# Three-branch attention layer with window, top-k and memory heads, prompt and decode

A Trainium2 kernel in raw Bass, and a series of changes to it. Each change is traced through the code, then its result is given.

The kernel projects memory and tokens, runs attention over the prompt and over the sampled tokens, and then applies the output projection, handing data between stages through HBM scratch. In `attend`, the tensor engine makes scores and value products in PSUM, the vector engine adds biases and picks the top 256 keys by bisection followed by an eight-way maximum, and the scalar engine handles the activation work. Most vector instructions in the selection go through `link`, which increments `step` on completion and waits for that count. Semaphores order the engines; the `Tally` objects turn a group, a tile and a step into the count to wait for. `attend_sampled` first transposes cached keys for eight sequences through the buffers `nat` and `nat2`, which are refilled in each pass of a loop.

## The inputs

The reference program's inputs, by name, type and shape:

~~~text
x_prompt: float32 [1, 4096, 1024]
x_sample: float32 [8, 8, 1024]
mem_prompt: float32 [1, 256, 1024]
cache_win_k: float32 [1, 8, 1024, 2, 64]
cache_win_v: float32 [1, 8, 1024, 2, 64]
cache_dsa_k: float32 [1, 80, 128, 2, 64]
cache_dsa_v: float32 [1, 80, 128, 2, 64]
cache_idx_k: float32 [1, 80, 128, 64]
cache_mem_k: float32 [1, 8, 256, 4, 64]
cache_mem_v: float32 [1, 8, 256, 4, 64]
page_table: int32 [8, 8]
g_in: float32 [1, 1024]
w_in: float32 [1, 1024, 3144]
w_out: float32 [1, 1024, 1024]
g_mem: float32 [1, 1024]
w_mem_kv: float32 [1, 1024, 512]
g_final: float32 [1024]
~~~

## The kernel

This version passes the check below. Parts that the changes do not touch are left out, as marked.

~~~python
from contextlib import ExitStack
import numpy as np
import concourse.bass as bass
from concourse import mybir
F32 = mybir.dt.float32
BF16 = mybir.dt.bfloat16
U16 = mybir.dt.uint16
I32 = mybir.dt.int32
ALU = mybir.AluOpType
ACT = mybir.ActivationFunctionType
AX = mybir.AxisListType
P = 128
D = 1024
SEQ = 4096
NT = SEQ // P
NSEQ = 8
TDEC = 8
NDEC = NSEQ * TDEC
PAST = 1024
PAGE = 128
PAGES = PAST // PAGE
HD = 64
MEM = 256
EPS = 1e-6
TOPK = 256
KD = D // P
SCALE = HD ** -0.5
IDX_SCALE = HD ** -0.5 * 8 ** -0.5
NEG = -1.0e30
FAR = -3.0e38
AQ, AK, AV, AG, BQ, BK, BV, IQ, IK, IW, BG, CQ, CG, ZW = (
    0, 384, 512, 640, 1024, 1408, 1536, 1664, 2176, 2240, 2248, 2632, 2888, 3144)
ZCHUNKS = [(c, min(512, ZW - c)) for c in range(0, ZW, 512)]
NZ = len(ZCHUNKS)
T_IQ, T_AQ, T_BQ, T_CQ, T_AK, T_BK, T_IK, T_N = 0, 4, 7, 10, 12, 13, 14, 15
TW = T_N * P
ROT = 16
WINDOW = 2048
PATTERNS = ((128, 1), (512, 4), (2048, 16))
def project_memory(nc, ins, outs, scr):
    with ExitStack() as ctx:
        def sb(name, shape, dt=F32):
            return ctx.enter_context(nc.sbuf_tensor("m_" + name, shape, dt))
        def sem(name):
            return ctx.enter_context(nc.semaphore("m_" + name))
# ... lines 46 to 54 left out
        tr = [ctx.enter_context(nc.psum_tensor(f"m_tr{i}", [P, 4, P], F32)) for i in range(4)]
        zp = [ctx.enter_context(nc.psum_tensor(f"m_zp{i}", [P, 512], F32)) for i in range(2)]
        kp = [ctx.enter_context(nc.psum_tensor(f"m_kp{i}", [P, 2, P], F32)) for i in range(2)]
# ... lines 58 to 63 left out
        def _(sp):
            sp.dma_start(x[:, :, :], ins["mem_prompt"].rearrange("(t p) d -> p t d", p=P)).then_inc(loaded, 16)
            sp.dma_start(ident[:, :], ins["ident"]).then_inc(loaded, 16)
            sp.dma_start(w[:, :, :], ins["w_mem_kv"].rearrange("(k p) n -> p k n", p=P)).then_inc(loaded, 16)
            sp.dma_start(g[:, :], ins["g_mem"].rearrange("(k p) -> p k", p=P),
                         allow_slow_non_contiguous=True).then_inc(loaded, 16)
            for t in range(2):
                sp.wait_ge(z_done, t + 1)
                sp.dma_start(outs["mem_k"][t * P:(t + 1) * P, :], z[:, t, 0:256]).then_inc(stored, 16)
                sp.dma_start(outs["mem_v"][t * P:(t + 1) * P, :], z[:, t, 256:512]).then_inc(stored, 16)
            sp.wait_ge(kT_ready, 2)
            sp.dma_start(scr["mem_kT"], mT[:, :, :, :].rearrange("p h t n -> p (h t n)"))\
                .then_inc(stored, 16)
            sp.wait_ge(stored, 5 * 16)
        @block.scalar
        def _(act):
            act.wait_ge(loaded, 64)
            for t in range(2):
                act.activation(junk[:, t, :], x[:, t, :], ACT.Square, accum_out=ssq[:, t:t + 1]).then_inc(squared, 1)
            act.wait_ge(mean_done, 1)
            act.activation(sd[:, :], ms[:, :], ACT.Sqrt).then_inc(root_done, 1)
            act.wait_ge(rstd_done, 1)
            for t in range(2):
                act.wait_ge(z_ready, t + 1)
                act.activation(z[:, t, :], zp[t][:, :], ACT.Copy, scale=rstd[:, t:t + 1]).then_inc(z_done, 1)
        @block.vector
        def _(dve):
            dve.wait_ge(loaded, 64)
            for k in range(KD):
                dve.tensor_scalar(w[:, k, :], w[:, k, :], g[:, k:k + 1], None, ALU.mult).then_inc(w_scaled, 1)
            dve.wait_ge(squared, 2)
            dve.tensor_scalar(ms[:, :], ssq[:, :], 1.0 / D, EPS, ALU.mult, ALU.add).then_inc(mean_done, 1)
            dve.wait_ge(root_done, 1)
            dve.reciprocal(rstd[:, :], sd[:, :]).then_inc(rstd_done, 1)
            for t in range(2):
                for h in range(2):
                    dve.wait_ge(x_turned, 2 * t + h + 1)
                    dve.tensor_copy(xT[:, t, 4 * h:4 * h + 4, :], tr[2 * t + h][:, :, :]).then_inc(xT_ready, 1)
            for t in range(2):
                dve.wait_ge(k_turned, t + 1)
                dve.tensor_copy(mT[:, :, t, :], kp[t][:, :, :]).then_inc(kT_ready, 1)
        @block.tensor
        def _(pe):
            pe.wait_ge(loaded, 64)
            for t in range(2):
                for k in range(KD):
                    mm = pe.transpose(tr[2 * t + k // 4][:, k % 4, :], x[:, t, k * P:(k + 1) * P], ident[:, :])
                    if k % 4 == 3:
                        mm.then_inc(x_turned, 1)
            pe.wait_ge(w_scaled, KD)
            for t in range(2):
                pe.wait_ge(xT_ready, 2 * t + 2)
                for k in range(KD):
                    mm = pe.matmul(zp[t][:, :], xT[:, t, k, :], w[:, k, :], start=(k == 0), stop=(k == KD - 1))
                mm.then_inc(z_ready, 1)
            for t in range(2):
                pe.wait_ge(z_done, t + 1)
                for h in range(2):
                    mm = pe.transpose(kp[t][:, h, :], z[:, t, h * P:(h + 1) * P], ident[:, :])
                mm.then_inc(k_turned, 1)
def project_tokens(nc, ins, outs, scr):
    NLAST = NT // 2
    with ExitStack() as ctx:
        def sb(name, shape, dt=F32):
            return ctx.enter_context(nc.sbuf_tensor("t_" + name, shape, dt))
        def sem(name):
            return ctx.enter_context(nc.semaphore("t_" + name))
# ... lines 131 to 145 left out
        xp = [ctx.enter_context(nc.psum_tensor(f"t_xp{i}", [P, 4, P], F32)) for i in range(2)]
        zp = [ctx.enter_context(nc.psum_tensor(f"t_zp{i}", [P, 512], F32)) for i in range(2)]
        tp = [ctx.enter_context(nc.psum_tensor(f"t_tp{i}", [P, 4, P], F32)) for i in range(2)]
# ... lines 149 to 166 left out
            def load(u, p, t, sample=False):
                src = ins["x_sample"] if sample else ins["x_prompt"][bass.ts(t, P), :]
                rows = NDEC if sample else P
                sp.dma_start(x[0:rows, p, :], src).then_inc(x_in[p], 16)
# ... lines 171 to 278 left out
            def recip(u, p):
                dve.wait_ge(root_done, 2 * u + p + 1)
                dve.reciprocal(rstd[:, p:p + 1], sd[:, p:p + 1]).then_inc(rstd_done, 1)
# ... lines 282 to 303 left out
                    def cut(v, a, b):
                        return v[:, :, :, a:b] if pair else v[:, :, a:b]
# ... lines 306 to 362 left out
        def _(pe):
# ... lines 364 to 384 left out
            def tile(u, p, prev=None, ahead=None, start=False, prev_start=False):
                pe.wait_ge(xT_ready, 2 * (2 * u + p) + 2)
                for c, (a, n) in enumerate(ZCHUNKS):
# ... lines 388 to 396 left out
                    mm.then_inc(z_ready, 1)
            pe.wait_ge(const_in, 48)
            turn_x(0, 0, start=True)
            pe.wait_ge(w_scaled, KD)
# ... lines 401 to 408 left out
    def __init__(self, sem, credit, per, tiles):
        self.sem, self.credit, self.per = sem, credit, per
        self.base = [credit + sum(p * n for p, n in zip(per[:g], tiles[:g])) for g in range(len(per))]
    def at(self, g, j, k):
        if isinstance(j, int):
            return self.base[g] + j * self.per[g] + k
        return j * self.per[g] + (self.base[g] + k)
# ... lines 416 to 423 left out
def spans(lo, hi):
    return [(c, min(512, hi - c)) for c in range(lo, hi, 512)]
# ... lines 426 to 438 left out
            self.heads += [Attend("B", h, b_chunks) for h in order]
        self.n_idx = 8 * len(self.b_chunks)
        self.first = [0]
        for a in self.heads:
            self.first.append(self.first[-1] + len(a.chunks))
        self.n_att = self.first[-1]
        self.n_a = sum(len(a.chunks) for a in self.heads if a.kind == "A")
        self.s_all = self.n_idx + self.n_att
ROUNDS = 24
LINKS = 6 + 3 * ROUNDS + 17
def attend(nc, tag, R, nseq, groups, io):
    tiles = [g.tiles for g in groups]
    W = max([g.width for g in groups] + [512])
    SW = max(sum(w for _, w in a.chunks) for g in groups for a in g.heads)
    topk = any(g.b_chunks for g in groups)
    lastw = io["causal_width"]
    ptw = R if nseq == 1 else nseq * (R // nseq * (nseq + 1))
    with ExitStack() as ctx:
        def sb(name, shape, dt=F32):
            return ctx.enter_context(nc.sbuf_tensor(f"{tag}_{name}", shape, dt))
        def tally(name, credit, per):
            return Tally(ctx.enter_context(nc.semaphore(f"{tag}_{name}")), credit, [per(g) for g in groups], tiles)
        io["open"](ctx, sb)
        ident, q_sb = io["ident"], io["q"]
        S = sb("S", [R, 2, SW])
        PT = sb("PT", [P, 2, 4, ptw])
# ... lines 465 to 471 left out
        if topk:
            X = sb("X", [R, W])
            relu = sb("relu", [R, 4, 512])
            Y = sb("Y", [R, W])
            GE = Y[:, :].bitcast(BF16)[:, 0:W]
            GT = Y[:, :].bitcast(BF16)[:, W:2 * W]
# ... lines 478 to 485 left out
        SC = [ctx.enter_context(nc.psum_tensor(f"{tag}_SC{i}", [P, 512], F32)) for i in range(4)]
        TP = [ctx.enter_context(nc.psum_tensor(f"{tag}_TP{i}", [P, 4, R], F32)) for i in range(2)]
        OP = [ctx.enter_context(nc.psum_tensor(f"{tag}_OP{i}", [P, 512], F32)) for i in range(2)]
# ... lines 489 to 503 left out
        ac_in = tally("ac_in", 16, lambda g: 32)
        b_in = tally("b_in", 16, lambda g: 16)
        bias_in = tally("bias_in", 16, lambda g: 16)
        causal_in = tally("causal_in", 16, lambda g: 16)
        iw_in = tally("iw_in", 16, lambda g: 16)
        o_stored = tally("o_stored", 16, lambda g: 16)
        const_in = ctx.enter_context(nc.semaphore(f"{tag}_const_in"))
        keys_in = [ctx.enter_context(nc.semaphore(f"{tag}_keys_in{g}")) for g in range(len(groups))]
        set_up = ctx.enter_context(nc.semaphore(f"{tag}_set_up"))
        passed = ctx.enter_context(nc.semaphore(f"{tag}_passed"))
        sp_passed = ctx.enter_context(nc.semaphore(f"{tag}_sp_passed"))
        copied = ctx.enter_context(nc.semaphore(f"{tag}_copied"))
        sems = dict(s_ready=s_ready, s_biased=s_biased, idx_added=idx_added, step=step, q_in=q_in, ac_in=ac_in,
                    b_in=b_in, bias_in=bias_in, causal_in=causal_in, iw_in=iw_in, o_stored=o_stored, o_out=o_out,
                    const_in=const_in, keys_in=keys_in, copied=copied, sp_passed=sp_passed)
        block = ctx.enter_context(nc.Block())
        def wait(eng, t, g, j, k):
            eng.wait_ge(t.sem, t.at(g, j, k))
        def over_tiles(eng, g, body):
            if groups[g].tiles == 1:
                body(g, 0)
            else:
                with eng.Fori(0, groups[g].tiles) as j:
                    body(g, j)
        @block.gpsimd
        def _(pool):
            for t in (s_ready, relu_ready, idx_added, s_biased, max_ready, exp_done, p_turned, pT_ready, pv_done,
                      inv_ready, o_out, step, q_in, ac_in, b_in, bias_in, causal_in, iw_in, o_stored):
                pool.sem_inc(t.sem, t.credit)
            pool.memset(zero_bias[:, :], 0.0).then_inc(set_up, 1)
            if nseq > 1:
                pool.memset(PT[:, :, :, :], 0.0).then_inc(set_up, 1)
            else:
                pool.sem_inc(set_up, 1)
        @block.sync
        def _(sp):
            if topk:
                sp.dma_start(pow2[:, :], io["pow2"][0:R, :]).then_inc(const_in, 16)
                sp.dma_start(ranks[:, :], io["ranks"][0:R, :]).then_inc(const_in, 16)
            else:
                sp.sem_inc(const_in, 32)
            io["sync"](sp, sems, o_sb)
        @block.tensor
        def _(pe):
            def bank_free(g, j, n):
                G = groups[g]
# ... lines 550 to 561 left out
            def head_scores(g, j, a):
                G = groups[g]
                A = G.heads[a]
# ... lines 565 to 572 left out
            def values(g, j, a, i):
                G = groups[g]
                A = G.heads[a]
# ... lines 576 to 588 left out
            def head_values(g, j, a):
                G = groups[g]
                A = G.heads[a]
# ... lines 592 to 603 left out
            def tile(g, j):
                G = groups[g]
# ... lines 606 to 613 left out
                for a in range(len(G.heads)):
                    if a + 1 < len(G.heads):
                        head_scores(g, j, a + 1)
                    head_values(g, j, a)
            pe.wait_ge(const_in, io["n_const"])
            pe.wait_ge(set_up, io["n_set_up"])
            for g in range(len(groups)):
                if io["n_keys"]:
                    pe.wait_ge(keys_in[g], io["n_keys"])
                over_tiles(pe, g, tile)
        @block.scalar
        def _(act):
            def head(g, j, a):
                G = groups[g]
                A = G.heads[a]
# ... lines 629 to 643 left out
            def out(g, j, a):
                A = groups[g].heads[a]
# ... lines 646 to 651 left out
            def tile(g, j):
                G = groups[g]
# ... lines 654 to 666 left out
        def _(dve):
            def c(i):
                return col[:, i:i + 1]
            RMIN, RMAX, RANGE, MID, MARGIN, CNT, STEP, HI, LO, KTH, RK, FEW, MANY, T1, CUT, C2, REST, FLOOR, BIG = range(19)
            def head(g, j, a):
                G = groups[g]
                A = G.heads[a]
                base = A.chunks[0][0]
                if a == 0:
                    wait(dve, bias_in, g, j, 16)
                for i, (c0, w) in enumerate(A.chunks):
                    n = G.first[a] + i
                    if i == 0:
                        wait(dve, p_turned, g, j, G.first[a - 1] if a >= 2 else 0)
                    wait(dve, s_ready, g, j, G.n_idx + n + 1)
                    dve.sem_inc(passed, 1)
                    bias = {"A": io["biasA"], "B": biasB if topk else None, "C": zero_bias}[A.kind]
                    dve.tensor_tensor_reduce(S[:, a % 2, c0 - base:c0 - base + w], SC[(G.n_idx + n) % 4][0:R, 0:w],
                                             bias[:, c0 - base:c0 - base + w], SCALE, FAR, ALU.add, ALU.max,
                                             mc[:, a % 2, i:i + 1]).then_inc(s_biased.sem, 1)
                wait(dve, s_biased, g, j, G.first[a + 1])
                k = len(A.chunks)
                dve.tensor_scalar(mjunk[:, a % 2, 0:k], mc[:, a % 2, 0:k], -1.0, None, ALU.mult, ALU.min,
                                  accum_out=negm[:, a % 2:a % 2 + 1]).then_inc(max_ready.sem, 1)
            def inverse(g, j, a):
                wait(dve, exp_done, g, j, a + 1)
                if a >= 2:
                    wait(dve, o_out, g, j, a - 1)
                else:
                    wait(dve, o_out, g, j, 0)
                dve.reciprocal(linv[:, a % 2:a % 2 + 1], lsum[:, a % 2:a % 2 + 1]).then_inc(inv_ready.sem, 1)
            def tile(g, j):
                G = groups[g]
                nb, L = len(G.b_chunks), G.width
                lk = [0]
                def link(ins):
                    lk[0] += 1
                    ins.then_inc(step.sem, 1)
                    wait(dve, step, g, j, lk[0])
                def index_scores():
                    wait(dve, iw_in, g, j, 16)
                    for n in range(G.n_idx):
# ... lines 709 to 711 left out
                        wait(dve, relu_ready, g, j, n + 1)
                        if h == 0:
                            dve.tensor_scalar(x, r, io["iw"][:, 0:1], None, ALU.mult).then_inc(idx_added.sem, 1)
                        else:
                            wait(dve, idx_added, g, j, n - nb + 1)
                            dve.scalar_tensor_tensor(x, r, io["iw"][:, h:h + 1], x, ALU.mult, ALU.add)\
                                .then_inc(idx_added.sem, 1)
                    wait(dve, idx_added, g, j, G.n_idx)
                def bracket():
                    link(dve.tensor_reduce(c(RMIN), X[:, 0:L], AX.X, ALU.min))
                    wait(dve, causal_in, g, j, 16)
                    link(dve.tensor_tensor(X[:, L - lastw:L], X[:, L - lastw:L], io["causal"], ALU.add))
                    link(dve.tensor_reduce(c(RMAX), X[:, 0:L], AX.X, ALU.max))
                    link(dve.tensor_tensor(c(RANGE), c(RMAX), c(RMIN), ALU.subtract))
                    dve.tensor_scalar(wtab[:, :], pow2[:, :], c(RANGE), None, ALU.mult)
                    dve.scalar_tensor_tensor(c(T1), c(RMIN), -1.0, c(RMAX), ALU.mult, ALU.max)
                    link(dve.scalar_tensor_tensor(c(MID), c(RANGE), 0.5, c(RMIN), ALU.mult, ALU.add))
                    link(dve.scalar_tensor_tensor(c(MARGIN), c(T1), 2.0 ** -21, wtab[:, ROUNDS:ROUNDS + 1],
                                                  ALU.mult, ALU.add))
                def rounds(k0, k1):
                    for k in range(k0, k1):
                        link(dve.tensor_scalar(GE[:, 0:L], X[:, 0:L], c(MID), None, ALU.is_ge, ALU.add,
                                               accum_out=c(CNT)))
                        link(dve.tensor_scalar(c(STEP), c(CNT), float(TOPK), 0.5, ALU.is_ge, ALU.subtract))
                        link(dve.scalar_tensor_tensor(c(MID), c(STEP), wtab[:, k + 1:k + 2], c(MID),
                                                      ALU.mult, ALU.add))
                def select():
                    dve.tensor_tensor(c(HI), c(MID), c(MARGIN), ALU.add)
                    link(dve.tensor_tensor(c(LO), c(MID), c(MARGIN), ALU.subtract))
                    link(dve.tensor_scalar(Y[:, 0:L], X[:, 0:L], c(HI), FAR, ALU.is_gt, ALU.mult))
                    link(dve.tensor_tensor(Y[:, 0:L], Y[:, 0:L], X[:, 0:L], ALU.add))
                    dve.sem_inc(passed, 1)
                    link(dve.max(top8[:, :], Y[:, 0:L]))
                    link(dve.tensor_scalar(GT[:, 0:L], X[:, 0:L], c(HI), None, ALU.is_gt, ALU.add, accum_out=c(CNT)))
                    link(dve.tensor_scalar(c(RK), c(CNT), -1.0, float(TOPK), ALU.mult, ALU.add))
                    dve.tensor_scalar(c(FEW), c(RK), 8.0, None, ALU.is_le)
                    dve.tensor_scalar(c(MANY), c(RK), 8.0, None, ALU.is_gt)
                    link(dve.tensor_scalar(pick[:, :], ranks[:, :], c(RK), None, ALU.is_equal))
                    link(dve.tensor_tensor_reduce(pick[:, :], pick[:, :], top8[:, :], 1.0, 0.0, ALU.mult, ALU.add,
                                                  c(KTH)))
                    link(dve.tensor_tensor(c(KTH), c(KTH), c(FEW), ALU.mult))
# ... lines 753 to 770 left out
                        if n == 0:
                            rounds(0, ROUNDS)
                        select()
                    head(g, j, a)
                    if a:
                        inverse(g, j, a - 1)
                    if nb and a < n:
                        rounds(ROUNDS * a // n, ROUNDS * (a + 1) // n)
                inverse(g, j, len(G.heads) - 1)
            dve.wait_ge(const_in, io["n_const"])
            dve.wait_ge(set_up, 2)
            for g in range(len(groups)):
                over_tiles(dve, g, tile)
def attend_prompt(nc, ins, outs, scr):
    NG, TG = NT // 4, 4
    groups = [Group(TG, spans(0, 512 * (g + 1)), spans(512 * max(0, g - 4), 512 * (g + 1)), "ABC")
              for g in range(NG)]
    t = {}
    S0 = WINDOW + 3 * P
# ... lines 790 to 804 left out
    def sync(sp, sems, o_sb):
        qkT = scr["qkT"]
        def load(which, g, j):
            rows = bass.ts(TG * g + j, P)
            if which == "q":
                sp.dma_start(t["q"][:, T_IQ:T_AQ, :], qkT[rows, T_IQ * P:T_AQ * P].rearrange("p (s c) -> p s c", c=P))\
                    .then_inc(sems["q_in"].sem, 16)
            elif which == "iw":
                sp.dma_start(t["iw"][:, :], scr["iw"][rows, :]).then_inc(sems["iw_in"].sem, 16)
            elif which == "b":
                sp.dma_start(t["q"][:, T_BQ:T_CQ, :], qkT[rows, T_BQ * P:T_CQ * P].rearrange("p (s c) -> p s c", c=P))\
                    .then_inc(sems["b_in"].sem, 16)
            elif which == "a":
                sp.dma_start(t["q"][:, T_AQ:T_BQ, :], qkT[rows, T_AQ * P:T_BQ * P].rearrange("p (s c) -> p s c", c=P))\
                    .then_inc(sems["ac_in"].sem, 16)
            elif which == "c":
                sp.dma_start(t["q"][:, T_CQ:T_AK, :], qkT[rows, T_CQ * P:T_AK * P].rearrange("p (s c) -> p s c", c=P))\
                    .then_inc(sems["ac_in"].sem, 16)
            elif which == "bias":
                n = 512 * min(g + 1, 5)
                off = S0 - (512 * min(g, 4) + j * P)
                sp.dma_start(t["biasA"][:, 0:n], ins["window"][:, bass.ds(off, n)]).then_inc(sems["bias_in"].sem, 16)
            elif which == "causal":
                sp.dma_start(t["causal"][:, :], ins["causal"][bass.ts(j, P), :]).then_inc(sems["causal_in"].sem, 16)
        def wait(name, g, j, k):
            sp.wait_ge(sems[name].sem, sems[name].at(g, j, k))
        def tile(g, j, nxt):
            G = groups[g]
            if nxt:
                wait("s_ready", g, j, G.n_idx)
                load("q", *nxt)
                wait("idx_added", g, j, G.n_idx)
                load("iw", *nxt)
                wait("s_ready", g, j, G.n_idx + G.first[G.first_b])
                load("a", *nxt)
                load("c", *nxt)
                wait("s_biased", g, j, G.n_a)
                sp.sem_inc(sems["sp_passed"], 1)
                load("bias", *nxt)
                wait("step", g, j, LINKS)
                load("causal", *nxt)
                wait("s_ready", g, j, G.s_all)
                load("b", *nxt)
            wait("o_out", g, j, len(G.heads))
            sp.dma_start(scr["o"][bass.ts(TG * g + j, P), :], o_sb[:, :]).then_inc(sems["o_stored"].sem, 16)
        for which in ("q", "iw"):
            load(which, 0, 0)
        for name, src in (("ident", ins["ident"]), ("ckT", scr["mem_kT"].rearrange("p (h n) -> p h n", h=2)),
                          ("cv", outs["mem_v"].rearrange("(t p) c -> p t c", p=P))):
            dst = t[name][:, :] if name == "ident" else t[name][:, :, :]
            sp.dma_start(dst, src).then_inc(sems["const_in"], 16)
        for g in range(NG):
            rows = slice(512 * g, 512 * (g + 1))
            for name, src, c in (("ikT", qkT, T_IK * P), ("akT", qkT, T_AK * P), ("av", scr["akv"], P),
                                 ("bkT", qkT, T_BK * P), ("bv", outs["dsa_v"], 0)):
                view = src[rows, c:c + P].rearrange("(t p) c -> p t c", p=P)
                dst = (t[name][:, 4 * g:4 * g + 4, :] if name in ("av", "bv") else
                       t[name][:, rows].rearrange("p (t c) -> p t c", c=P))
                sp.dma_start(dst, view).then_inc(sems["keys_in"][g], 16)
            if g == 0:
                for which in ("a", "c", "bias", "causal", "b"):
                    load(which, 0, 0)
        for i, name in enumerate(("win_k", "win_v")):
            sp.dma_start(outs[name], scr["akv"][SEQ - 2048:SEQ, i * P:(i + 1) * P]).then_inc(sems["copied"], 16)
        for g in range(NG):
            with sp.Fori(0, TG - 1) as j:
                tile(g, j, (g, j + 1))
            tile(g, TG - 1, (g + 1, 0) if g + 1 < NG else None)
        sp.wait_ge(sems["copied"], 32)
        sp.wait_ge(sems["o_stored"].sem, 16 + 16 * NT)
    io = {"open": opened, "query": lambda kind, slot, half, n: t["q"][HD * half:HD * half + HD, slot, :],
          "key": key, "value": value, "sync": sync, "ident": None, "q": None,
# ... lines 877 to 879 left out
def attend_sampled(nc, ins, outs, scr, tag, kinds):
    R, KEYS = NDEC, PAST + P
    NB = KEYS // P
    paged = kinds == "B"
    groups = [Group(1, spans(0, KEYS), spans(0, KEYS), kinds)]
    DIAG = NSEQ * (R // NSEQ * (NSEQ + 1))
    with ExitStack() as ctx:
        def sb(name, shape, dt=F32):
            return ctx.enter_context(nc.sbuf_tensor(f"{tag}k_{name}", shape, dt))
        def sem(name):
            return ctx.enter_context(nc.semaphore(f"{tag}k_{name}"))
# ... lines 891 to 910 left out
            if A.kind == "C":
                return v2[:, n, blk, A.head * HD:(A.head + 1) * HD]
            return v[:, n, blk, A.half * HD:(A.half + 1) * HD]
        with ExitStack() as inner:
            nat = inner.enter_context(nc.sbuf_tensor(f"{tag}k_nat", [P, PAGES, P], F32))
            nat2 = inner.enter_context(nc.sbuf_tensor(f"{tag}k_nat2", [P, PAGES, P], F32))
            table = inner.enter_context(nc.sbuf_tensor(f"{tag}k_table", [1, NSEQ * PAGES], I32))
            NBANK = 4 if paged else 3
            tr = [inner.enter_context(nc.psum_tensor(f"{tag}k_tr{i}", [P, 512], F32)) for i in range(NBANK)]
            passed, cleared, once_in, table_in, loaded, turned, kT_ready, masked = (
                sem(n) for n in ("passed", "cleared", "once_in", "table_in", "loaded", "turned", "kT_ready", "masked"))
            block = inner.enter_context(nc.Block())
            @block.gpsimd
            def _(pool):
                pool.memset(qm[:, :, :], 0.0).then_inc(cleared, 1)
                pool.memset(v[:, :, NB - 1, :], 0.0).then_inc(cleared, 1)
                pool.memset(kT[:, :, PAST:KEYS], 0.0).then_inc(cleared, 1)
                pool.memset(kT2[:, :, PAST:KEYS] if paged else v2[:, 0:1, 0, 0:1], 0.0).then_inc(cleared, 1)
            @block.sync
            def _(sp):
                new = scr["qkT"][SEQ:SEQ + P, :]
                sp.dma_start(ident[:, :], ins["ident"]).then_inc(once_in, 16)
                sp.dma_start(q[:, :, :], new[:, 0:12 * P].rearrange("p (s c) -> p s c", c=P)[:, :, 0:R])\
                    .then_inc(once_in, 16)
                sp.dma_start(table[:, :], ins["page_table"]).then_inc(table_in, 16)
                sp.wait_ge(cleared, 4)
                slots = [(kT, T_BK), (kT2, T_IK)] if paged else [(kT, T_AK)]
                for dst, slot in slots:
                    sp.dma_start(dst[:, :, PAST:PAST + TDEC],
                                 new[:, slot * P:slot * P + R].rearrange("p (n t) -> p n t", n=NSEQ))\
                        .then_inc(once_in, 16)
                sp.dma_start(v[0:TDEC, :, NB - 1, :],
                             outs["dsa_v_s" if paged else "win_v_s"].rearrange("(n t) c -> t n c", n=NSEQ))\
                    .then_inc(once_in, 16)
                sp.wait_ge(table_in, 16)
                def sequence(n, start):
                    if not start:
                        sp.wait_ge(turned, NBANK * n)
                        sp.sem_inc(passed, 1)
                    if paged:
                        for b in range(PAGES):
                            page = sp.value_load(table[0:1, bass.ds(n * PAGES + b, 1)], min_val=0,
                                                 max_val=ins["cache_idx_k"].shape[0] // PAGE - 1)
                            rows = bass.ds(page * PAGE, PAGE)
                            sp.dma_start(nat[:, b, :], ins["cache_dsa_k"][rows, :]).then_inc(loaded, 16)
                            sp.dma_start(v[:, bass.ds(n, 1), b, :], ins["cache_dsa_v"][rows, :].unsqueeze(1))\
                                .then_inc(loaded, 16)
                            for i in range(2):
                                sp.dma_start(nat2[:, b, i * HD:(i + 1) * HD], ins["cache_idx_k"][rows, :])\
                                    .then_inc(loaded, 16)
                    else:
                        rows, mem = bass.ds(n * PAST, PAST), bass.ds(n * MEM, MEM)
                        sp.dma_start(nat[:, :, :], ins["cache_win_k"][rows, :].rearrange("(b p) c -> p b c", p=P))\
                            .then_inc(loaded, 16)
                        sp.dma_start(v[:, bass.ds(n, 1), 0:PAGES, :].rearrange("p n b c -> p (n b) c"),
                                     ins["cache_win_v"][rows, :].rearrange("(b p) c -> p b c", p=P))\
                            .then_inc(loaded, 16)
                        sp.dma_start(nat2[:, 0:4, :].rearrange("p (b h) c -> p b (h c)", b=2),
                                     ins["cache_mem_k"][mem, :].rearrange("(b p) c -> p b c", p=P))\
                            .then_inc(loaded, 16)
                        sp.dma_start(v2[:, bass.ds(n, 1), :, :].rearrange("p n b c -> p (n b) c"),
                                     ins["cache_mem_v"][mem, :].rearrange("(b p) c -> p b c", p=P))\
                            .then_inc(loaded, 16)
                sequence(0, True)
                with sp.Fori(1, NSEQ) as n:
                    sequence(n, False)
                sp.wait_ge(once_in, 16 * (3 + len(slots)))
            LOADS = 16 * (4 * PAGES if paged else 4)
            @block.tensor
            def _(pe):
                def sequence(n, start):
                    pe.wait_ge(loaded, LOADS * (n + 1))
                    for i in range(4 * NBANK):
                        if i % 4 == 0 and not start:
                            pe.wait_ge(kT_ready, NBANK * (n - 1) + i // 4 + 1)
                        if i < 8:
                            src = nat[:, i, :]
                        elif paged:
                            src = nat2[:, i - 8, :]
                        else:
                            src = nat2[:, 2 * (i % 2) + (i - 8) // 2, :]
                        mm = pe.transpose(tr[i // 4][:, i % 4 * P:(i % 4 + 1) * P], src, ident[:, :])
                        if i % 4 == 3:
                            mm.then_inc(turned, 1)
                pe.wait_ge(once_in, 16 * (4 + paged))
                sequence(0, True)
                with pe.Fori(1, NSEQ) as n:
                    sequence(n, False)
            @block.vector
            def _(dve):
                dve.wait_ge(once_in, 16 * (4 + paged))
                dve.wait_ge(cleared, 4)
                dve.tensor_copy(qm[:, :, :].rearrange("p s (n x) -> p s n x", n=NSEQ)[:, :, :, 0:TDEC],
                                q[:, :, :].rearrange("p s (n t) -> p s n t", n=NSEQ)).then_inc(masked, 1)
                with dve.Fori(0, NSEQ) as n:
                    for b in range(NBANK):
                        dve.wait_ge(turned, NBANK * n + b + 1)
                        to, c = (kT, b * 512) if b < 2 else (kT2, (b - 2) * 512)
                        dve.tensor_copy(to[:, bass.ds(n, 1), c:c + 512].rearrange("p n c -> p (n c)"), tr[b][:, :])\
                            .then_inc(kT_ready, 1)
        def sync(sp, sems, o_sb):
            for name, amount in (("q_in", 16), ("ac_in", 32), ("b_in", 16)):
                sp.sem_inc(sems[name].sem, amount)
            sp.dma_start(iw[:, :], scr["iw"][SEQ:SEQ + R, :]).then_inc(sems["iw_in"].sem, 16)
            sp.dma_start(causal[:, :], ins["causal_s"]).then_inc(sems["causal_in"].sem, 16)
            sp.dma_start(biasA[:, :], ins["window_s"]).then_inc(sems["bias_in"].sem, 16)
            sp.wait_ge(sems["o_out"].sem, sems["o_out"].at(0, 0, len(groups[0].heads)))
            for a, b in (((384, 768),) if paged else ((0, 384), (768, 1024))):
                sp.dma_start(scr["o"][SEQ:SEQ + R, a:b], o_sb[:, a:b]).then_inc(sems["copied"], 16)
            sp.wait_ge(sems["copied"], 16 if paged else 32)
            for name in ("iw_in", "causal_in", "bias_in"):
                sp.wait_ge(sems[name].sem, 32)
        io.update(key=key, value=value, sync=sync)
        attend(nc, tag, R, NSEQ, groups, io)
def project_out(nc, ins, outs, scr):
    NLAST = NT // 2
    with ExitStack() as ctx:
        def sb(name, shape, dt=F32):
            return ctx.enter_context(nc.sbuf_tensor("f_" + name, shape, dt))
        def sem(name):
            return ctx.enter_context(nc.semaphore("f_" + name))
# ... lines 1032 to 1037 left out
        tp = [ctx.enter_context(nc.psum_tensor(f"f_tp{i}", [P, 512], F32)) for i in range(2)]
        zp = [ctx.enter_context(nc.psum_tensor(f"f_zp{i}", [P, 512], F32)) for i in range(4)]
# ... lines 1040 to 1054 left out
        def _(sp):
            def load(u, p, start):
                last = isinstance(u, int) and u == NLAST
                if not start:
                    sp.wait_ge(h_ready, 4 * u + 2 * p - 2)
                rows = bass.ts(2 * u + p, P)
                if last:
                    sp.dma_start(x[0:NDEC, p, :], ins["x_sample"]).then_inc(t_in[p], 16)
                    sp.dma_start(o[0:NDEC, p, :], scr["o"][SEQ:SEQ + NDEC, :]).then_inc(t_in[p], 16)
                    sp.dma_start(gate[0:NDEC, p, :], scr["gate"][SEQ:SEQ + NDEC, :]).then_inc(t_in[p], 16)
                else:
                    sp.dma_start(x[:, p, :], ins["x_prompt"][rows, :]).then_inc(t_in[p], 16)
                    sp.dma_start(o[:, p, :], scr["o"][rows, :]).then_inc(t_in[p], 16)
                    sp.dma_start(gate[:, p, :], scr["gate"][rows, :]).then_inc(t_in[p], 16)
            sp.dma_start(ident[:, :], ins["ident"]).then_inc(const_in, 16)
            load(0, 0, True)
            load(0, 1, True)
            for k in range(KD):
                sp.dma_start(w[:, k, :], ins["w_out"][k * P:(k + 1) * P, :]).then_inc(const_in, 16)
            sp.dma_start(gf[:, :], ins["g_final"].to_broadcast([P, D])).then_inc(const_in, 16)
            with sp.Fori(1, NLAST) as u:
                load(u, 0, False)
                load(u, 1, False)
            load(NLAST, 0, False)
        @block.gpsimd
        def _(pool):
            def store(u, p, start):
                last = isinstance(u, int) and u == NLAST
                pool.wait_ge(y_ready, 2 * u + p + 1)
                if last:
                    pool.dma_start(outs["y_s"], y[0:NDEC, p, :]).then_inc(stored[p], 16)
                else:
                    pool.dma_start(outs["y_p"][bass.ts(2 * u + p, P), :], y[:, p, :]).then_inc(stored[p], 16)
            run(pool, store)
            pool.wait_ge(stored[0], 16 * (NLAST + 1))
            pool.wait_ge(stored[1], 16 * NLAST)
        @block.vector
        def _(dve):
            def mix(u, p, start):
                dve.wait_ge(t_in[p], 48 * (u + 1))
                dve.tensor_tensor(o[:, p, :], o[:, p, :], gate[:, p, :], ALU.mult).then_inc(mixed, 1)
                for i in range(2):
                    dve.wait_ge(turned, 4 * u + 2 * p + i + 1)
                    if not start and i == 0:
                        dve.wait_ge(z_ready, 4 * u + 2 * p - 2)
                    dve.tensor_copy(mixT[:, p, i * 512:(i + 1) * 512], tp[i][:, :]).then_inc(mixT_ready, 1)
            def residual(u, p, start):
# ... lines 1102 to 1113 left out
                dve.tensor_tensor(y[:, p, :], y[:, p, :], gf[:, :], ALU.mult).then_inc(y_ready, 1)
            dve.wait_ge(const_in, 16 * (KD + 2))
            mix(0, 0, True)
            mix(0, 1, True)
# ... lines 1118 to 1127 left out
        def _(act):
            def norm(u, p, start):
                act.wait_ge(h_ready, 4 * u + 2 * p + 2)
                act.activation(junk[:, :], h[:, p, :], ACT.Square, accum_out=ssq[:, p:p + 1]).then_inc(squared, 1)
                act.wait_ge(mean_done, 2 * u + p + 1)
                act.activation(sd[:, p:p + 1], ms[:, p:p + 1], ACT.Sqrt).then_inc(root_done, 1)
                if not start:
                    act.wait_ge(stored[p], 16 * u)
                act.wait_ge(rstd_done, 2 * u + p + 1)
                act.activation(y[:, p, :], h[:, p, :], ACT.Copy, scale=rstd[:, p:p + 1]).then_inc(scaled, 1)
            run(act, norm)
        @block.tensor
        def _(pe):
            def turn(u, p, start):
                pe.wait_ge(mixed, 2 * u + p + 1)
                for k in range(KD):
                    if k % 4 == 0 and not start:
                        pe.wait_ge(mixT_ready, 4 * u + 2 * p - 1 + k // 4)
                    mm = pe.transpose(tp[k // 4][:, k % 4 * P:(k % 4 + 1) * P], o[:, p, k * P:(k + 1) * P],
                                      ident[:, :])
                    if k % 4 == 3:
                        mm.then_inc(turned, 1)
            def product(u, p, start):
                pe.wait_ge(mixT_ready, 4 * u + 2 * p + 2)
                for i in range(2):
                    if not start:
                        pe.wait_ge(h_ready, 4 * u + 2 * p - 3 + i)
                    for k in range(KD):
                        mm = pe.matmul(zp[2 * p + i][:, :], mixT[:, p, k * P:(k + 1) * P],
                                       w[:, k, i * 512:(i + 1) * 512], start=(k == 0), stop=(k == KD - 1))
                    mm.then_inc(z_ready, 1)
            pe.wait_ge(const_in, 16 * (KD + 2))
            turn(0, 0, True)
            turn(0, 1, False)
            product(0, 0, True)
            turn(1, 0, False)
            product(0, 1, True)
            with pe.Fori(1, NLAST) as u:
                turn(u, 1, False)
                product(u, 0, False)
                turn(u + 1, 0, False)
                product(u, 1, False)
            product(NLAST, 0, False)
SCRATCH = {"mem_kT": (P, 2 * MEM), "akv": (SEQ, 256), "iw": ((NT + 1) * P, 8), "gate": ((NT + 1) * P, D),
           "qkT": ((NT + 1) * P, TW), "o": ((NT + 1) * P, D)}
def shape_tables():
# ... lines 1174 to 1187 left out
    causal = np.where(np.arange(512)[None, :] <= np.arange(512)[:, None], 0.0, NEG).astype(f)
    causal_s = np.where(np.arange(P)[None, :] <= t, 0.0, NEG).astype(f)
    pow2 = np.tile(2.0 ** -np.arange(ROUNDS + 1), (P, 1)).astype(f)
    ranks = np.tile(np.arange(1, 9), (P, 1)).astype(f)
    return {"ident": np.eye(P, dtype=f), "rope": rope, "window": window, "window_s": window_s,
            "causal": causal, "causal_s": causal_s, "pow2": pow2, "ranks": ranks}
def build(nc, ins, outs, scr):
    project_memory(nc, ins, outs, scr)
    project_tokens(nc, ins, outs, scr)
    attend_prompt(nc, ins, outs, scr)
    attend_sampled(nc, ins, outs, scr, "b", "B")
    attend_sampled(nc, ins, outs, scr, "a", "AC")
    project_out(nc, ins, outs, scr)
_OUTS = [("y_p", (SEQ, D)), ("y_s", (NDEC, D)),
         ("win_k", (2048, 128)), ("win_v", (2048, 128)), ("win_k_s", (NDEC, 128)), ("win_v_s", (NDEC, 128)),
         ("dsa_k", (SEQ, 128)), ("dsa_v", (SEQ, 128)), ("idx_k", (SEQ, HD)),
         ("dsa_k_s", (NDEC, 128)), ("dsa_v_s", (NDEC, 128)), ("idx_k_s", (NDEC, HD)),
         ("mem_k", (MEM, 256)), ("mem_v", (MEM, 256))]
_SHAPES = [(1, SEQ, D), (NSEQ, TDEC, D), (1, 1, 2048, 2, HD), (1, 1, 2048, 2, HD), (1, NSEQ, TDEC, 2, HD),
           (1, NSEQ, TDEC, 2, HD), (1, 1, SEQ, 2, HD), (1, 1, SEQ, 2, HD), (1, 1, SEQ, HD),
           (1, NSEQ, TDEC, 2, HD), (1, NSEQ, TDEC, 2, HD), (1, NSEQ, TDEC, HD),
           (1, 1, MEM, 4, HD), (1, 1, MEM, 4, HD)]
def kernel(**inputs):
# ... lines 1211 to 1226 left out
    for name, a in given.items():
        a = _np.ascontiguousarray(a)
        arrays[f"in_{name}"] = a
        ins[name] = nc.dram_tensor(f"in_{name}", a.shape, _mybir.dt.from_np(a.dtype), kind="ExternalInput").ap()
    for name, shape in _OUTS:
        outs[name] = nc.dram_tensor(f"out_{name}", shape, F32, kind="ExternalOutput").ap()
    for name, shape in SCRATCH.items():
        scr[name] = nc.dram_tensor(f"scr_{name}", shape, F32, kind="Internal").ap()
# ... lines 1235 to 1239 left out
~~~

## The check

Each version is built for the chip and then run in the instruction-level simulator with its race detector on. The run must end, and the outputs must be finite and agree with the reference within bounds. A version can fail by a data race (a PSUM bank conflict among them), a semaphore race, a deadlock, NaN or inf, wrong values, a read of memory that it has not written, or a refusal by the build. The simulator fills memory that was never written with NaN and refuses most reads of bytes that still belong to an earlier tile.

## Change 1, to the kernel above

~~~diff
--- before.py
+++ after.py
@@ -445,7 +445,7 @@
         self.n_a = sum(len(a.chunks) for a in self.heads if a.kind == "A")
         self.s_all = self.n_idx + self.n_att
 ROUNDS = 24
-LINKS = 6 + 3 * ROUNDS + 17
+LINKS = 5 + 3 * ROUNDS + 17
 def attend(nc, tag, R, nseq, groups, io):
     tiles = [g.tiles for g in groups]
     W = max([g.width for g in groups] + [512])
@@ -718,7 +718,7 @@
                                 .then_inc(idx_added.sem, 1)
                     wait(dve, idx_added, g, j, G.n_idx)
                 def bracket():
-                    link(dve.tensor_reduce(c(RMIN), X[:, 0:L], AX.X, ALU.min))
+                    dve.tensor_reduce(c(RMIN), X[:, 0:L], AX.X, ALU.min)
                     wait(dve, causal_in, g, j, 16)
                     link(dve.tensor_tensor(X[:, L - lastw:L], X[:, L - lastw:L], io["causal"], ALU.add))
                     link(dve.tensor_reduce(c(RMAX), X[:, 0:L], AX.X, ALU.max))
@@ -777,7 +777,7 @@
                     if nb and a < n:
                         rounds(ROUNDS * a // n, ROUNDS * (a + 1) // n)
                 inverse(g, j, len(G.heads) - 1)
-            dve.wait_ge(const_in, io["n_const"])
+            dve.wait_ge(const_in, 32)
             dve.wait_ge(set_up, 2)
             for g in range(len(groups)):
                 over_tiles(dve, g, tile)
~~~

The change takes the `RMIN` reduce in `bracket` out of `link`, lowers `LINKS` by one, and makes the vector engine's opening wait on `const_in` 32 instead of `io["n_const"]`. Two things are to be checked: whether the `RMIN` reduce is ordered before the causal add that writes `X` and before the read of `RMIN`, and whether `const_in` at 32 means that `pow2` and `ranks` have landed.

The reduce reads `X[:, 0:L]` and writes `c(RMIN)`. The next vector instruction is the causal add, which rewrites `X[:, L - lastw:L]`. Between them stands only `wait(dve, causal_in, g, j, 16)`, and that semaphore is raised by the sync engine's load of `causal`. The add's write into `X` is therefore unordered against the reduce's read. The `RANGE` subtract reads `RMIN` only after two linked instructions that were each waited for, so that use holds.

The changed opening wait stands ahead of `over_tiles(dve, g, tile)`, before any `bracket`, so its fault is met first. In `attend_prompt` the sync engine issues `pow2` and `ranks` on `const_in`, then the `q` and `iw` loads, then `ident`, `ckT` and `cv` on `const_in` again: five times 16, or 80. The Trainium skill's page "DMA: Bandwidth & Descriptors" states that completion is not FIFO per issuing engine, and that DMAs in flight on one semaphore fill each other's count. `ckT` and `cv` alone can supply 32 while `pow2` and `ranks` are in flight, so the wait is a semaphore race.

Verdict: it fails with a semaphore race.

Result: the version failed with a semaphore race.

~~~text
SemaphoreRace: DVE (I-15431) waits for semaphore $158 p_const_in >= 32, which can be met by SP (I-1608) (incremented it to 16), SP (I-1609) (incremented it to 32) and also by SP (I-1613) (incremented it to 64), SP (I-1614) (incremented it to 80): on hardware the wait may pass after either.
~~~

## Change 2, to the kernel above

This one passes the check and is taken as given; some later changes start from it.

~~~diff
--- before.py
+++ after.py
@@ -917,8 +917,8 @@
             table = inner.enter_context(nc.sbuf_tensor(f"{tag}k_table", [1, NSEQ * PAGES], I32))
             NBANK = 4 if paged else 3
             tr = [inner.enter_context(nc.psum_tensor(f"{tag}k_tr{i}", [P, 512], F32)) for i in range(NBANK)]
-            passed, cleared, once_in, table_in, loaded, turned, kT_ready, masked = (
-                sem(n) for n in ("passed", "cleared", "once_in", "table_in", "loaded", "turned", "kT_ready", "masked"))
+            cleared, once_in, table_in, loaded, turned, kT_ready, masked = (
+                sem(n) for n in ("cleared", "once_in", "table_in", "loaded", "turned", "kT_ready", "masked"))
             block = inner.enter_context(nc.Block())
             @block.gpsimd
             def _(pool):
@@ -946,7 +946,7 @@
                 def sequence(n, start):
                     if not start:
                         sp.wait_ge(turned, NBANK * n)
-                        sp.sem_inc(passed, 1)
+                        sp.wait_ge(table_in, 16)
                     if paged:
                         for b in range(PAGES):
                             page = sp.value_load(table[0:1, bass.ds(n * PAGES + b, 1)], min_val=0,
~~~

## Change 3, on top of change 2

~~~diff
--- before.py
+++ after.py
@@ -445,7 +445,7 @@
         self.n_a = sum(len(a.chunks) for a in self.heads if a.kind == "A")
         self.s_all = self.n_idx + self.n_att
 ROUNDS = 24
-LINKS = 6 + 3 * ROUNDS + 17
+LINKS = 5 + 3 * ROUNDS + 17
 def attend(nc, tag, R, nseq, groups, io):
     tiles = [g.tiles for g in groups]
     W = max([g.width for g in groups] + [512])
@@ -510,12 +510,10 @@
         const_in = ctx.enter_context(nc.semaphore(f"{tag}_const_in"))
         keys_in = [ctx.enter_context(nc.semaphore(f"{tag}_keys_in{g}")) for g in range(len(groups))]
         set_up = ctx.enter_context(nc.semaphore(f"{tag}_set_up"))
-        passed = ctx.enter_context(nc.semaphore(f"{tag}_passed"))
-        sp_passed = ctx.enter_context(nc.semaphore(f"{tag}_sp_passed"))
         copied = ctx.enter_context(nc.semaphore(f"{tag}_copied"))
         sems = dict(s_ready=s_ready, s_biased=s_biased, idx_added=idx_added, step=step, q_in=q_in, ac_in=ac_in,
                     b_in=b_in, bias_in=bias_in, causal_in=causal_in, iw_in=iw_in, o_stored=o_stored, o_out=o_out,
-                    const_in=const_in, keys_in=keys_in, copied=copied, sp_passed=sp_passed)
+                    const_in=const_in, keys_in=keys_in, copied=copied)
         block = ctx.enter_context(nc.Block())
         def wait(eng, t, g, j, k):
             eng.wait_ge(t.sem, t.at(g, j, k))
@@ -679,7 +677,6 @@
                     if i == 0:
                         wait(dve, p_turned, g, j, G.first[a - 1] if a >= 2 else 0)
                     wait(dve, s_ready, g, j, G.n_idx + n + 1)
-                    dve.sem_inc(passed, 1)
                     bias = {"A": io["biasA"], "B": biasB if topk else None, "C": zero_bias}[A.kind]
                     dve.tensor_tensor_reduce(S[:, a % 2, c0 - base:c0 - base + w], SC[(G.n_idx + n) % 4][0:R, 0:w],
                                              bias[:, c0 - base:c0 - base + w], SCALE, FAR, ALU.add, ALU.max,
@@ -718,7 +715,7 @@
                                 .then_inc(idx_added.sem, 1)
                     wait(dve, idx_added, g, j, G.n_idx)
                 def bracket():
-                    link(dve.tensor_reduce(c(RMIN), X[:, 0:L], AX.X, ALU.min))
+                    dve.tensor_reduce(c(RMIN), X[:, 0:L], AX.X, ALU.min)
                     wait(dve, causal_in, g, j, 16)
                     link(dve.tensor_tensor(X[:, L - lastw:L], X[:, L - lastw:L], io["causal"], ALU.add))
                     link(dve.tensor_reduce(c(RMAX), X[:, 0:L], AX.X, ALU.max))
@@ -740,7 +737,6 @@
                     link(dve.tensor_tensor(c(LO), c(MID), c(MARGIN), ALU.subtract))
                     link(dve.tensor_scalar(Y[:, 0:L], X[:, 0:L], c(HI), FAR, ALU.is_gt, ALU.mult))
                     link(dve.tensor_tensor(Y[:, 0:L], Y[:, 0:L], X[:, 0:L], ALU.add))
-                    dve.sem_inc(passed, 1)
                     link(dve.max(top8[:, :], Y[:, 0:L]))
                     link(dve.tensor_scalar(GT[:, 0:L], X[:, 0:L], c(HI), None, ALU.is_gt, ALU.add, accum_out=c(CNT)))
                     link(dve.tensor_scalar(c(RK), c(CNT), -1.0, float(TOPK), ALU.mult, ALU.add))
@@ -777,7 +773,7 @@
                     if nb and a < n:
                         rounds(ROUNDS * a // n, ROUNDS * (a + 1) // n)
                 inverse(g, j, len(G.heads) - 1)
-            dve.wait_ge(const_in, io["n_const"])
+            dve.wait_ge(const_in, 32)
             dve.wait_ge(set_up, 2)
             for g in range(len(groups)):
                 over_tiles(dve, g, tile)
@@ -839,7 +835,6 @@
                 load("a", *nxt)
                 load("c", *nxt)
                 wait("s_biased", g, j, G.n_a)
-                sp.sem_inc(sems["sp_passed"], 1)
                 load("bias", *nxt)
                 wait("step", g, j, LINKS)
                 load("causal", *nxt)
@@ -946,7 +941,6 @@
                 def sequence(n, start):
                     if not start:
                         sp.wait_ge(turned, NBANK * n)
-                        sp.wait_ge(table_in, 16)
                     if paged:
                         for b in range(PAGES):
                             page = sp.value_load(table[0:1, bass.ds(n * PAGES + b, 1)], min_val=0,
~~~

The change removes `passed`, `sp_passed` and the repeated `table_in` wait, takes the `RMIN` reduce out of `link` with `LINKS` one lower, and sets the vector engine's `const_in` wait to 32. Two things are to be checked: whether `const_in` at 32 proves `pow2` and `ranks` loaded in `attend_prompt`, and whether the `RMIN` reduce is ordered before the causal add into `X`.

In `attend_prompt` five DMAs add 16 each to `const_in`. The sync engine issues `pow2` and `ranks`, enters `io["sync"]`, issues the `q` and `iw` loads, and then issues `ident`, `ckT` and `cv`, none of these loads waiting for an earlier one. The total is 80, and each DMA reaches its own 16 independently of issue order. A count of 32 can come from `pow2` and `ranks`, from `ckT` and `cv`, or from parts of several transfers. In the sampled calls only 32 is ever added, so 32 is the full count there. In the prompt call `dve.wait_ge(const_in, 32)` can pass with `pow2` still in flight, which is a semaphore race.

The `RMIN` reduce reads `X[:, 0:L]` and no longer increments `step`. The following causal add writes `X[:, L - lastw:L]` after a wait on `causal_in`, which a DMA raises, so nothing orders that write behind the reduce's read. This second fault lies inside `bracket`, within `tile`. The `const_in` wait stands ahead of all tiles on the vector engine and is met first.

Verdict: it fails with a semaphore race.

Result: the version failed with a semaphore race.

~~~text
SemaphoreRace: DVE (I-15416) waits for semaphore $158 p_const_in >= 32, which can be met by SP (I-1608) (incremented it to 16), SP (I-1609) (incremented it to 32) and also by SP (I-1613) (incremented it to 64), SP (I-1614) (incremented it to 80): on hardware the wait may pass after either.
~~~

## Change 4, on top of change 2

~~~diff
--- before.py
+++ after.py
@@ -946,7 +946,6 @@
                 def sequence(n, start):
                     if not start:
                         sp.wait_ge(turned, NBANK * n)
-                        sp.wait_ge(table_in, 16)
                     if paged:
                         for b in range(PAGES):
                             page = sp.value_load(table[0:1, bass.ds(n * PAGES + b, 1)], min_val=0,
~~~

The change removes the wait on `table_in` that `sequence` in `attend_sampled` made in every pass after the first. Two things are to be checked: whether the single `table_in` wait before `sequence(0, True)` covers every later `value_load` from `table`, and whether the wait on `turned` alone keeps the new loads off `nat` and `nat2` until their transposes have finished.

The load of `page_table` into `table` is issued once and adds 16 to `table_in`. The sync engine executes `sp.wait_ge(table_in, 16)` before `sequence(0, True)`. Every `sp.value_load` runs on that same engine further down its stream, in the first call or in the seven passes of `sp.Fori(1, NSEQ)`, and reads indices `n * PAGES + b` from 0 to 63. The table has landed before the first of these reads and is loaded no second time, so one wait covers all 64.

In the paged run one pass has 16 transposes: `i` from 0 to 7 reads `nat`, 8 to 15 reads `nat2`, and `turned` rises at 3, 7, 11 and 15. The other run has 12 transposes and 3 increments. Matmuls complete in program order, so the last increment means that all reads of the pass are done. The next pass of transposes waits for `loaded` at `LOADS * (n + 1)`, which needs the loads behind `sp.wait_ge(turned, NBANK * n)`. For `n` of 3, paged, `turned` stands at exactly 12 once that wait passes, and the new loads find both buffers free.

Verdict: it passes the check.

Result: the version passed the check.

## Change 5, to the kernel above

~~~diff
--- before.py
+++ after.py
@@ -445,7 +445,7 @@
         self.n_a = sum(len(a.chunks) for a in self.heads if a.kind == "A")
         self.s_all = self.n_idx + self.n_att
 ROUNDS = 24
-LINKS = 6 + 3 * ROUNDS + 17
+LINKS = 5 + 3 * ROUNDS + 17
 def attend(nc, tag, R, nseq, groups, io):
     tiles = [g.tiles for g in groups]
     W = max([g.width for g in groups] + [512])
@@ -718,7 +718,7 @@
                                 .then_inc(idx_added.sem, 1)
                     wait(dve, idx_added, g, j, G.n_idx)
                 def bracket():
-                    link(dve.tensor_reduce(c(RMIN), X[:, 0:L], AX.X, ALU.min))
+                    dve.tensor_reduce(c(RMIN), X[:, 0:L], AX.X, ALU.min)
                     wait(dve, causal_in, g, j, 16)
                     link(dve.tensor_tensor(X[:, L - lastw:L], X[:, L - lastw:L], io["causal"], ALU.add))
                     link(dve.tensor_reduce(c(RMAX), X[:, 0:L], AX.X, ALU.max))
~~~

The change issues the `RMIN` reduce in `bracket` without `link`, so that it neither increments `step` nor is waited for, and lowers `LINKS` by one. Two things are to be checked: whether the reduce is ordered before the causal add that overwrites part of `X` and before the read of `RMIN`, and whether `LINKS` equals the increments of `step` in each tile.

The reduce reads all of `X[:, 0:L]`; the causal add after it reads and rewrites `X[:, L - lastw:L]`, the tail of the same row. In the starting kernel `link` made the reduce increment `step` and made the engine wait for it. Now the only line between the two is `wait(dve, causal_in, g, j, 16)`, which the sync engine's DMA of `causal` satisfies. The last vector completion waited for is that of `idx_added`, before the reduce. The Trainium skill's page "VectorE: DVE Perf Modes" calls the pause between vector instructions a start-to-start gap, not a data-visibility fence. The add may therefore write `X` while the reduce's read is not known to be finished, which is a data race on `X`.

`RMIN` is first read by the `RANGE` subtract, behind the linked add and the linked `RMAX` reduce, so that read holds. `bracket` held six links and now holds five, while `LINKS` falls from 95 to 94. Both sides drop by one, so the counts still agree; the write into `X` is what breaks.

Verdict: it fails with a data race.

Result: the version failed with a data race.

~~~text
RaceCondition: Single-core race (core 0)
WRITE(p_X) without proper synchronization with prior op READ(p_X) which is DVE instruction #1500, but this WRITE is only synchronized with DVE instructions through #1499.
Prior Instruction I-16186 : DVE TensorReduce wait:S[p_idx_added]>=R[DVE_tmp_16183] out=[dt.float32@p_col_set:[[24, 128], [1, 1]]] in=[dt.float32@p_X_set:[[4096, 128], [1, 1024]]] op=AluOpType.min axis=AxisListType.X 
Current Instruction I-16188 : DVE TensorTensor wait:S[p_causal_in]>=R[DVE_tmp_16100] out=[dt.float32@p_X_set+512:[[4096, 128], [1, 512]]] in=[dt.float32@p_X_set+512:[[4096, 128], [1, 512]], dt.float32@p_causal_set:[[512, 128], [1, 512]]] op=AluOpType.add  update:S[p_step]++1
~~~
